# A change to a kernel

A Trainium2 kernel in raw Bass. Each change is traced through the code before it is run; then its result is given, and at the end why.

## The inputs

From the reference program:

~~~python
D_MODEL = 1024
BATCH = 1
SEQ = 128
DEPTH = 1
DEC_BATCH = 1
DEC_SEQ = 512
PAST_LEN = 128
GRID_W = 64
EPS = 1e-6
FOURIER_GROUPS = 8
FOURIER_GROUP_DIM = 128
FOURIER_DIM = FOURIER_GROUPS * FOURIER_GROUP_DIM
D_INNER = 2 * D_MODEL
HEAD_DIM = 64
N_HEADS = D_INNER // HEAD_DIM
N_GROUPS = 4
HEADS_PER_GROUP = N_HEADS // N_GROUPS
D_STATE = 128
GN = N_GROUPS * D_STATE
CONV_DIM = D_INNER + 2 * GN
CONV_W = 5
CHUNK = 128
COL_Z = FOURIER_DIM
COL_XBC = COL_Z + D_INNER
COL_DT = COL_XBC + CONV_DIM
COL_GATE = COL_DT + 2 * N_HEADS
D_IN_PROJ = COL_GATE + 2 * D_MODEL
PEER_HEADS = 8
N_KEYS = 128
N_EXPERTS = N_KEYS * N_KEYS
D_KEY = 256
HALF_KEY = D_KEY // 2
TOPK = 16
TOKEN_BLOCK = 128
kernel_name = 'hybrid_fnet_ssd_peer_diffusion_step'
_drawn_inputs = setup_inputs
def setup_inputs(seed: int = 0) -> dict:
    key = jax.random.key(seed)
    ks = jax.random.split(key, 32)
    f32 = jnp.float32
    nrm = lambda k, shape, s: jax.random.normal(k, shape, f32) * s
    dt0 = jnp.exp(jax.random.uniform(ks[14], (DEPTH, 2, N_HEADS), f32, np.log(1e-3), np.log(1e-1)))
    return {
        'x_prompt': nrm(ks[0], (BATCH, SEQ, D_MODEL), 1.0),
        'x_sample': nrm(ks[1], (DEC_BATCH, DEC_SEQ, D_MODEL), 1.0),
        'state_ssd': nrm(ks[2], (DEC_BATCH, DEPTH, 2, N_HEADS, HEAD_DIM, D_STATE), 0.1),
        'c': nrm(ks[3], (DEC_BATCH, D_MODEL), 1.0),
        'c_ctx': nrm(ks[4], (D_MODEL,), 1.0),
        'w_ada': nrm(ks[5], (DEPTH, D_MODEL, 6 * D_MODEL), 0.3 * D_MODEL ** -0.5),
        'b_ada': nrm(ks[6], (DEPTH, 6 * D_MODEL), 0.02),
        'norm_mix_pre': 1.0 + nrm(ks[7], (DEPTH, D_MODEL), 0.02),
        'norm_mix_post': 1.0 + nrm(ks[8], (DEPTH, D_MODEL), 0.02),
        'norm_ffn_pre': 1.0 + nrm(ks[9], (DEPTH, D_MODEL), 0.02),
        'norm_ffn_post': 1.0 + nrm(ks[10], (DEPTH, D_MODEL), 0.02),
        'w_in': nrm(ks[11], (DEPTH, D_MODEL, D_IN_PROJ), D_MODEL ** -0.5),
        'w_conv': nrm(ks[12], (DEPTH, CONV_W, CONV_DIM), CONV_W ** -0.5),
        'b_conv': nrm(ks[13], (DEPTH, CONV_DIM), 0.02),
        'a_log': jnp.log(jax.random.uniform(ks[15], (DEPTH, 2, N_HEADS), f32, 1.0, 16.0)),
        'dt_bias': dt0 + jnp.log(-jnp.expm1(-dt0)),
        'd_skip': 1.0 + nrm(ks[16], (DEPTH, 2, N_HEADS), 0.1),
        'ssd_norm': 1.0 + nrm(ks[17], (DEPTH, D_INNER), 0.02),
        'w_fourier': nrm(ks[18], (DEPTH, FOURIER_DIM, D_MODEL), FOURIER_DIM ** -0.5),
        'w_ssd_out': nrm(ks[19], (DEPTH, D_INNER, D_MODEL), D_INNER ** -0.5),
        'w_out': nrm(ks[20], (DEPTH, D_MODEL, D_MODEL), D_MODEL ** -0.5),
        'peer_query': nrm(ks[21], (DEPTH, D_MODEL, PEER_HEADS * D_KEY), D_MODEL ** -0.5),
        'peer_sub_keys': nrm(ks[22], (DEPTH, PEER_HEADS, 2, N_KEYS, HALF_KEY), HALF_KEY ** -0.5),
        'peer_u': nrm(ks[23], (DEPTH, N_EXPERTS, D_MODEL), D_MODEL ** -0.5),
        'peer_v': nrm(ks[24], (DEPTH, N_EXPERTS, D_MODEL), D_MODEL ** -0.5),
    }
def setup_inputs(seed=0):
    import zlib
    import numpy as np
    out = dict(_drawn_inputs(seed))
    spreads = {}
    factors = {'state_ssd': 3.555,
     'norm_mix_post': 4.766,
     'norm_ffn_post': 8.0,
     'd_skip': 2.868,
     'ssd_norm': 4.597}
    for name, (base, spread) in spreads.items():
        noise = np.random.default_rng([zlib.crc32(name.encode()), seed]).standard_normal(out[name].shape)
        drawn = base * np.exp(spread * noise) if base else spread * noise
        out[name] = __import__('jax').numpy.asarray(drawn.astype(out[name].dtype))
    for name, factor in factors.items():
        out[name] = (out[name] * factor).astype(out[name].dtype)
    return out
~~~

## The kernel

This version passes the check below. Parts that the changes do not touch are left out, as marked.

~~~python
from contextlib import ExitStack, contextmanager
import numpy as np
import concourse.bass as bass
from concourse import mybir
from concourse.bass import ds
F32 = mybir.dt.float32
BF16 = mybir.dt.bfloat16
U32 = mybir.dt.uint32
U16 = mybir.dt.uint16
I32 = mybir.dt.int32
ACT = mybir.ActivationFunctionType
ALU = mybir.AluOpType
AX = mybir.AxisListType
P = 128
D = 1024
KT = D // P
NT = 5
LAT = (NT - 1) * P
TOK = NT * P
HEADS, HD, NG = 32, 64, 4
HG = HEADS // NG
GC = HG * HD
DI = HEADS * HD
TAPS = 5
COL_Z, COL_X = 1024, 3072
COL_B, COL_C = COL_X + DI, COL_X + DI + NG * P
COL_DT = COL_X + DI + 2 * NG * P
COL_GATE = COL_DT + 2 * HEADS
D_IN = COL_GATE + 2 * D
PH, TOPK, NKEY = 8, 16, 128
EPS = 1e-6
GELU_C, GELU_A = float(np.sqrt(2 / np.pi)), 0.044715
NEG = -1e30
LOWEST = -3.0e38
NS = NT * PH
SH1, SC1, GA1, SH2, SC2, GA2 = range(6)
JOB_ADA, JOB_XBC, JOB_U, JOB_TAIL = 0, 12, 20, 22
CTX, LAT4 = (0,), (1, 2, 3, 4)
STAGES = ("GB0", "SO0", "SO1", "GB1", "SO2", "SO3", "WO0", "WO1")
TAIL = ([("c", n) for n in ("Z0", "Z1", "Z2", "Z3", "FO0", "FO1", "GA0", "GA1") + STAGES]
        + [("c", f"Q{j}") for j in range(4)]
        + [("l", n) for n in ("FO0", "FO1", "GA0", "GA1", "Z0", "Z1", "Z2", "Z3") + STAGES]
        + [("l", f"Q{j}") for j in range(4)])
TILES = {"c": CTX, "l": LAT4}
JOB = {job: JOB_TAIL + i for i, job in enumerate(TAIL)}
def product_numbers():
    q, first = 10, {}
    for who, name in TAIL:
        if name[0] != "Q":
            first[who, name] = q
            q += len(TILES[who])
    return first
Q = product_numbers()
def q_end(who, name):
    return Q[who, name] + len(TILES[who])
def gate_numbers():
    n, first = 0, {}
    for who, name in TAIL:
        if name[:2] in ("Z0", "Z1", "Z2", "Z3", "GA", "SO"):
            first[who, name] = n
            n += len(TILES[who])
    return first
G = gate_numbers()
def g_end(who, name):
    return G[who, name] + len(TILES[who])
SQ_Y = {(0, j): j + 1 for j in range(4)}
SQ_Y.update({(t, j): 8 + 4 * j + t - 1 for j in range(4) for t in LAT4})
SQ_M = {(0, 0): 5, (0, 1): 6}
SQ_X = {0: 7}
WO_ORDER = (3, 4, 1, 2)
for n_, t_ in enumerate(WO_ORDER):
    SQ_M[t_, 0], SQ_M[t_, 1], SQ_X[t_] = 24 + 3 * n_, 25 + 3 * n_, 26 + 3 * n_
ROOT_Y = {"c": 1, "l": 4}
ROOT_M, ROOT_N = {0: 2}, {0: 3}
for n_, t_ in enumerate(WO_ORDER):
    ROOT_M[t_], ROOT_N[t_] = 5 + 2 * n_, 6 + 2 * n_
def out_product(t, j):
    return Q["l", "WO0"] + 2 * WO_ORDER.index(t) + j
def query_unit(half, pair):
    return half + 4 * pair if half < 4 else 2 * half + pair
def unit_user(n):
    half, pair = (n % 4, n // 4) if n < 8 else divmod(n, 2)
    return 2 * (half // 2) + pair
T_NORM1, T_XB, T_YC, T_MC, T_HC, T_YL, T_ML, T_HL = 0, 10, 38, 42, 44, 46, 62, 70
XB_UNITS = 7
EVEN = LAT // 2 + 1
LEAD = 20
CSTEPS = PH * TOPK + LEAD
WITH = {"FO0": (0, 1, 1, 0), "FO1": (4, 4, 4, 4), "GA0": (1, 2, 1, 2), "GA1": (2, 2, 2, 2), "Z0": (2, 2, 2, 2), "Z1": (2, 2, 2, 2),
        "Z2": (2, 2, 2, 2), "Z3": (2, 2, 2, 2), "GB0": (3, 2, 3, 2), "SO0": (3, 2, 3, 2), "SO1": (3, 2, 3, 2),
        "GB1": (3, 3, 3, 3), "SO2": (3, 2, 3, 2), "SO3": (2, 2, 2, 2), "POS": (5, 0, 0, 0),
        "WO0": (1, 1, 1, 1), "WO1": (1, 1, 1, 1)}
TOPS_AT = {2: (2, 3), 14: (4, 5), 26: (6, 7)}
def gates_before():
    at, done, s = {}, 0, 0
    places = [(name, i) for name in WITH if name[:2] != "WO" for i in range(4)]
    for name, i in places + [(name, i) for i in range(4) for name in ("WO0", "WO1")]:
        at[name, i] = []
        while done >= TOPK * (s + 1):
            at[name, i].append(s)
            s += 1
        done += WITH[name][i]
    return at, s, done
GATES, GATES_DONE, STEPS_DONE = gates_before()
PICKS = PH * TOPK
APART, WHOLE = (1, 2), (3, 4)
GATHERED = 3 * PICKS
APART_LEAD = 40
V_ROWS, U_ROWS, LATE_ROWS = (0, 1, 2, 3), (4, 5, 6, 7), (6, 7, 8, 9)
def row_slot(kind, k):
    j = k - PICKS
    if kind == "u":
        if j < 0:
            return U_ROWS[k % 4]
        return (U_ROWS + V_ROWS)[j % 8] if j < 32 else LATE_ROWS[j % 4]
    late = k - (GATHERED - APART_LEAD)
    return V_ROWS[k % 4] if late < 0 else (V_ROWS + LATE_ROWS)[late % 8]
ROW_ORDER = ([row for j in range(PICKS + LEAD) for row in [("u", j)] * (j < PICKS) + [("v", j - LEAD)] * (j >= LEAD)]
             + [row for j in range(2 * PICKS + APART_LEAD)
                for row in [("u", PICKS + j)] * (j < 2 * PICKS) + [("v", PICKS + j - APART_LEAD)] * (j >= APART_LEAD)])
def turns(slots):
    seen, number, before = {}, [], []
    for k, slot in enumerate(slots):
        before.append(seen.get(slot, (0, None))[1])
        seen[slot] = (seen.get(slot, (0, None))[0] + 1, k)
        number.append(seen[slot][0])
    return number, before
ROW_TURN, ROW_BEFORE = turns([row_slot(kind, k) for kind, k in ROW_ORDER])
ROW_NUMBER = {row: n for n, row in enumerate(ROW_ORDER)}
ASTEPS = 2 * PICKS + APART_LEAD
AHEAD_OF_SEARCH = 11
IN_TOP = 4
APART_BESIDE = (0, 0, 6, 6, 8, 8, 8, 8)
APART_TOP_BESIDE = {1: (0, 1), 5: (2, 3)}
APART_EARLY = 32
SOFTMAX_AT = 10
CANDS = TOPK + (TOPK - 1) * TOPK // 2
FEATURES_AT = 58
UNITS = 64
UNIT = 4
HOTS = 2
IN_TABLE = 16
FEATURES = 6
CODE_ROWS = FEATURES * IN_TABLE + 2
IN_BUILD = 44
APART_BUILD = [(u + 1) * IN_BUILD // UNITS - u * IN_BUILD // UNITS for u in range(UNITS)]
APART_BETWEEN = 104
HALF = NKEY // 2
FIRST_ORDER = list(range(0, 32)) + list(range(56, 64)) + list(range(32, 56))
SECOND_ORDER = list(range(HALF))
NSLOT = 6
BLOCKS = ([("u", i) for i in FIRST_ORDER]
          + [blk for i in SECOND_ORDER for blk in (("v", i), ("u", HALF + i))]
          + [("v", HALF + i) for i in SECOND_ORDER])
B_SLOT = ([n % NSLOT for n in range(HALF)] + [n % NSLOT for n in range(2 * HALF)] + [n % NSLOT for n in range(HALF)])
B_TURN, B_BEFORE = turns(B_SLOT)
B_NUMBER = {blk: n for n, blk in enumerate(BLOCKS)}
U_ORDER = FIRST_ORDER + [HALF + i for i in SECOND_ORDER]
S_NUMBER = {i: n for n, i in enumerate(U_ORDER)}
def after_step(n):
    return 16 * n + 24
START_1 = sum(APART_BESIDE) + APART_EARLY
START_BETWEEN = START_1 + sum(APART_BUILD)
START_LAST = START_BETWEEN + APART_BETWEEN
APART_TOP_AT = {46 if n == 4 else 54 if n == 6 else max(16 * n - 18, START_BETWEEN): (n, n + 1) for n in range(4, 2 * PH, 2)}
GATES_FIRST = (20, 36, 51)
def gates_of_apart():
    at = {}
    for n in range(2 * PH):
        step = after_step(n)
        if step + 8 < START_1:
            where = ("first", GATES_FIRST[n])
        elif step < START_BETWEEN:
            where = ("build", max(0, step - START_1) * UNITS // sum(APART_BUILD))
        elif step < START_LAST:
            where = ("between", (step - START_BETWEEN) * HALF // APART_BETWEEN)
        else:
            where = ("last",)
        at.setdefault(where, []).append(PH + n)
    return at
APART_GATES = gates_of_apart()
GROUPS, IN_GROUP = 8, 2 * P // 8
CHUNK = 4
MULT_LAG = 20
def mults_at():
    at = {}
    for n in range(HALF):
        at.setdefault(START_BETWEEN + (MULT_LAG + n) * APART_BETWEEN // HALF, []).append(n)
    return at
MULTS_AT = mults_at()
GATE_BANKS = (6, 7, 0, 1)
CODE_BANKS = ((4, 5), (2, 3))
NORM_STEP = max(PICKS + APART_LEAD, START_LAST)
NORM_TOPS = PH + min((pair[0] for j, pair in APART_TOP_AT.items() if j > NORM_STEP), default=2 * PH)
RESULT_1_AT = NORM_STEP + 8
BESIDE = {2: 3, 5: 4, 8: 5}
THIRDS = (0, 3, 6, KT)
COPY_AT = {u + 1: i for u, i in BESIDE.items()}
CONV_AT = {2: 2, 4: 3, 7: 4}
SILU_AT = {1: 0, 2: 1, 3: 2, 5: 3, 8: 4}
FOURIER_BESIDE = {0: 3, 1: 4, 2: 5, 3: 6, 4: 7, 6: 8, 8: 9}
TURN = (4, 3, 2, 1, 0)
STATES = [(1, 4), (1, 3), (1, 2), (1, 0), (0, 0), (0, 1), (0, 2), (0, 3)]
ADA_JOBS = 4
FIRST_DOT, DOTS_FROM, DOTS_TO, DOT_SLOTS = 16, 24, 32, 3
DOTS_AT = (7, 1)
LATE_DOTS = list(range(40, 48)) + list(range(32, 40)) + list(range(16, 24))
DOTS_BESIDE_Z = (1, 3, 2, 1)
DOTS_BESIDE_FOURIER = (1, 1, 1, 1, 1, 1, 1, 2)
FIRST_BANKS = {1: (6, 5), 3: (1, 0), 5: (1, 0)}
def xbc_banks(g, i):
    return FIRST_BANKS.get(i, (2, 3)) if isinstance(g, int) else (2, 3)
def loaded(n):
    slot, turn = n % 2, n // 2 - JOB_XBC // 2
    extra = 0
    if slot == 1 and n >= JOB_XBC:
        extra = min((n - JOB_XBC) // 2 + 1, NG)
    return 16 * (turn + 1 + extra)
class Chain:
    def __init__(self, eng, sem):
        self.eng, self.sem, self.n, self.marks = eng, sem, 0, 0
    def __call__(self, ins, wait=None):
        ins.then_inc(self.sem, 1)
        self.n, self.marks = self.n + 1, self.marks + 1
        if wait:
            wait(self.eng, self.sem, self.n)
        else:
            self.eng.wait_ge(self.sem, self.n)
    @contextmanager
    def loop(self, count, steps):
        start, before = self.n, self.marks
        with self.eng.Fori(0, count) as i:
            self.n = i * steps + start
            yield i
            assert self.marks - before == steps, (self.marks - before, steps)
        self.n, self.marks = start + count * steps, before + count * steps
def layer_kernel(nc, a, outs):
    y_out, st_out = outs
    with ExitStack() as ctx:
        def sb(name, shape, dt=F32):
            return ctx.enter_context(nc.sbuf_tensor(name, shape, dt))
        def sem(name):
            return ctx.enter_context(nc.semaphore(name))
        bank = [ctx.enter_context(nc.psum_tensor(f"bank{i}", [P, 512], F32)) for i in range(8)]
        shp = sb("shape_consts", [P, 7, P])
        sel = sb("sel_sb", [P, HEADS])
        ident, tri, ones = shp[:, 0, :], [shp[:, 1, :], shp[:, 2, :]], shp[:, 3, :]
        identb = sb("identb", [P, P], BF16)
        maskb = sb("maskb", [P, 2, P], BF16)
        eps = sb("eps", [P, 1])
        cond = sb("cond_sb", [P, KT, 2])
        adab = sb("adab_sb", [P, 48])
        mod = sb("mod", [P, 48, 2])
        norms = sb("norms_sb", [P, 4, KT])
        scl = sb("scl", [P, 4, KT, 2])
        ssdn = sb("ssdn_sb", [P, 16])
        convw = sb("convw_sb", [P, 24, TAPS])
        convb = sb("convb_sb", [P, 24])
        hrow = sb("hrow", [P, 3, 2 * HEADS])
        dsum = sb("dsum", [P, HEADS])
        selb = sb("selb", [P, HEADS], BF16)
        selg = sb("selg", [P, HG], BF16)
        stat = sb("stat", [P, 64])
        pad = sb("pad", [P, 32])
        KB = 256
        arena = sb("arena", [P, 200 * KB])
        def at(kb, n):
            o = int(kb * KB)
            assert o + n <= 200 * KB, (kb, n)
            return arena[:, o:o + n]
        tab = at(189, 7 * NT * 64).rearrange("p (i t h) -> p i t h", i=7, t=NT)
        dt_, dA, ncs, ecs, ecd, dtd, tmp = (tab[:, i] for i in range(7))
        wdt = at(197.75, KT * 64).rearrange("p (k h) -> p k h", k=KT)
        hT = at(0, KT * TOK).rearrange("p (k t) -> p k t", k=KT)
        ring = [at(20 + 16 * s, 16 * KB) for s in range(2)]
        Yf = at(52, NT * DI)
        Y = Yf.rearrange("p (j t c) -> p j t c", j=4, t=NT)
        x0 = at(92, NT * D).rearrange("p (t c) -> p t c", t=NT)
        pos0 = at(112, 4 * D).rearrange("p (t c) -> p t c", t=4)
        adar = at(52, 4 * D)
        ada_buf = ring + [at(kb, 16 * KB) for kb in (129.75, 163)]
        cond_rows = at(72, 2 * D).rearrange("p (c k) -> p c k", c=2)
        dot_rows = [at(80 + 4 * i, D) for i in range(DOT_SLOTS)]
        dot_out = [at(kb, D) for kb in (146, 152.5)]
        cond_rows_2 = [at(kb, D) for kb in (102, 194)]
        dot_rows_2 = [at(kb, D) for kb in (110, 114, 190)]
        dot_out_2 = at(152, D)
        dtT = at(150, TOK)
        xs = at(92, 4 * TOK).rearrange("p (i t) -> p i t", i=4)
        xtok = at(102, NT * GC).rearrange("p (t c) -> p t c", t=NT)
        Btok = at(112, TOK).rearrange("p (t c) -> p t c", t=NT)
        BT, CT = at(114.5, TOK), at(117, TOK)
        cin = at(119.5, 2 * 648).rearrange("p (s c) -> p s c", s=2)
        acc = at(124.625, 2 * 648).rearrange("p (s c) -> p s c", s=2)
        xd = at(129.75, 8 * 512).rearrange("p (s c) -> p s c", s=8)
        Ee = at(145.75, 4 * 512).rearrange("p (s j l) -> p s j l", s=4, j=4)
        Mm = at(153.75, 2 * 512).rearrange("p (s j l) -> p s j l", s=2, j=4)
        H = at(165.75, 8 * 512).rearrange("p (d s c) -> p d s c", d=2, s=4)
        cbT = at(181.75, TOK).rearrange("p (t c) -> p t c", t=NT)
        xD = at(184.25, 512)
        yt = at(186.25, 512)
        csT = at(158, NT * P).bitcast(BF16).rearrange("p (t d l) -> p t d l", t=NT, d=2)
        csb = at(161, NT * 96).bitcast(BF16).rearrange("p (t d k h) -> p t d k h", t=NT, d=2, k=3)
        cst = xs.rearrange("p i t -> p (i t)")[:, 512:1536].rearrange("p (d c) -> p d c", d=2)
        Us = [at(kb, NT * 512).rearrange("p (t c) -> p t c", t=NT) for kb in (92, 119.5)]
        odds = [at(150 + i, EVEN - 2) for i in range(2)]
        FT = at(158, KT * TOK).rearrange("p (k t) -> p k t", k=KT)
        Pq = at(132, 2 * (LAT + 2 * P)).rearrange("p (s t) -> p s t", s=2)
        posm = at(142, 4 * 512).rearrange("p (k t) -> p k t", k=4)
        gt = at(178, 4 * 512).rearrange("p (s c) -> p s c", s=4)
        chm = at(186.5, 3 * P).rearrange("p (i n) -> p i n", i=3)
        dump = [at(139.25, 512), at(198, 512)]
        yTc = at(92, 16 * P).rearrange("p (k t) -> p k t", k=16)
        yTl = [at(kb, 4 * LAT).rearrange("p (k t) -> p k t", k=4) for kb in (158, 54, 64, 74)]
        a_c = at(186, D)
        a_l = at(142, 4 * D).rearrange("p (t c) -> p t c", t=4)
        sBc = at(100, 512)
        sBl = at(102, 4 * 512).rearrange("p (t c) -> p t c", t=4)
        mTc = at(102, KT * P).rearrange("p (k t) -> p k t", k=KT)
        mTl = at(52, KT * LAT).rearrange("p (k t) -> p k t", k=KT)
        mix_c, x1_c, h2c = at(127.25, D), at(110, D), at(114, D)
        mix_l = at(68, 4 * D).rearrange("p (t c) -> p t c", t=4)
        x1_l = at(0, 4 * D).rearrange("p (t c) -> p t c", t=4)
        pos1 = at(142, 4 * D).rearrange("p (t c) -> p t c", t=4)
        rows = [[at(kb, D) for kb in two] for two in ((92, 84), (96, 88), (106, 158), (131.25, 162))]
        h2Tc = at(102, KT * P).rearrange("p (k t) -> p k t", k=KT)
        h2a = at(178, 2 * D).rearrange("p (t c) -> p t c", t=2)
        h2Tp = [at(kb, KT * 2 * P).rearrange("p (k t) -> p k t", k=KT) for kb in (52, 150)]
        keys_l = at(60, 16 * P).rearrange("p (i n) -> p i n", i=16)
        qTl = [at(100 + i, 2 * P) for i in range(8)]
        keys = at(190, 16 * P).rearrange("p (i n) -> p i n", i=16)
        qTc = at(92, 16 * P).rearrange("p (i t) -> p i t", i=16)
        score_c = at(102, 16 * P)
        def y_lhs(t):
            if t == 0:
                return lambda k: yTc[:, k, :]
            return lambda k: yTl[k // 4][:, k % 4, (t - 1) * P:t * P]
        def tile_of_T(all_tiles):
            return lambda t: lambda k: all_tiles[:, k, t * P:(t + 1) * P]
        def m_lhs(t):
            return (lambda k: mTc[:, k, :]) if t == 0 else (lambda k: mTl[:, k, (t - 1) * P:t * P])
        def a_out(t, o):
            return a_c[:, o] if t == 0 else a_l[:, t - 1, o]
        def sB(t, o):
            return sBc[:, o] if t == 0 else sBl[:, t - 1, o]
        def mix(t):
            return mix_c if t == 0 else mix_l[:, t - 1, :]
        def x1(t):
            return x1_c if t == 0 else x1_l[:, t - 1, :]
        def row(kind, t):
            return rows[kind][1 if t else 0]
        score_w = at(76, 2 * 16 * P).rearrange("p (t n) -> p t n", t=2)
        score_a = [at(kb, 2 * P) for kb in (*range(142, 150), *range(158, 162), 127.25, 128.25, 129.25, 130.25)]
        rowbuf = [at(kb, D) for kb in (166, 170, 174, 186, 92, 96, 190, 194, 110, 114)]
        pv_c, pv_a = at(135.25, D), [at(16, D), at(178, D)]
        tables_c = [at(125.75 + 0.5 * i, PICKS) for i in range(3)]
        tables_a = [at(kb, 2 * PICKS) for kb in (198, 199, 108)]
        ij_w = [at(kb, 2 * PICKS).rearrange("p (t n) -> p t n", t=2) for kb in (139.25, 140.25)]
        ij_all = at(139.25, 2 * PICKS).bitcast(BF16).rearrange("p (g n) -> p g n", g=4)
        d_w = at(109, 2 * PICKS).rearrange("p (t n) -> p t n", t=2)
        turned_w = at(131.25, 2 * P)
        features = at(132.25, FEATURES * P).bitcast(BF16).rearrange("p (t f k) -> p t f k", t=2, f=FEATURES)
        squares = at(135.25, 4 * PICKS)
        code_lhs = at(139.25, IN_TABLE * P // 2).bitcast(BF16).rearrange("p (n k) -> p n k", n=IN_TABLE)
        code_rhs = [at(kb, IN_TABLE * P // 2).bitcast(BF16).rearrange("p (g c) -> p g c", c=UNIT * P) for kb in (40, 143.25)]
        hot_i = [at(kb, UNIT * P).rearrange("p (t i) -> p t i", t=UNIT) for kb in (132.25, 134.25)]
# ... lines 367 to 372 left out
        def entries(which, n, count=1):
            first = PICKS
            got = tables_c[which][:, n:n + count] if n < first else tables_a[which][:, n - first:n - first + count]
            return got.bitcast(I32) if which == 0 else got
        IDX, DTAB, WTAB = range(3)
# ... lines 378 to 396 left out
        S = {}
        def s(name):
            if name not in S:
                S[name] = sem(name)
            return S[name]
        NAMES = ("consts_in cond_in cond_rows_in cond_rows_ready x_in pos_in w_free ada_free ada_dots ada_dots_2 cond_rows_2_in cond_rows_2_ready dtT_full dtT_out tr_act tm_full tm_free tr_full tr_free cond_ready ada_rows ada_done coef_ready "
# ... lines 403 to 420 left out
        features_far = nc.dram_tensor("features_far", (P, 2, FEATURES, P), BF16).ap()
        gates_far = nc.dram_tensor("gates_far", (GROUPS, P, HALF * IN_GROUP), F32).ap()
        block = ctx.enter_context(nc.Block())
        win = a["w_in"].rearrange("(k p) n -> p k n", p=P)
        CONSTS = ["shp", "sel", "ada_b", "norms", "ssd_norm", "conv_w", "conv_b", "a_log", "dt_bias", "d_skip"]
        def wait_alone(eng, semaphore, value):
            eng.wait_ge(semaphore, value)
            if not isinstance(value, int):
                eng.sem_inc(s("waited"), 1)
        @block.sync
        def _(sp):
# ... lines 432 to 434 left out
            def load_ada(n):
                dst = ada_buf[n].rearrange("p (k c) -> p k c", k=KT)
                sp.dma_start(dst, wada[:, :, 512 * n:512 * n + 512]).then_inc(ada_in[n], 16)
# ... lines 438 to 460 left out
            def load_group(g):
                load.slot = 0
                load(g * 2 + JOB_XBC, win[:, :, ds(g * GC + COL_X, GC)], GC)
                load.slot = 1
                load(g * 2 + JOB_XBC + 1, win[:, :, ds(g * P + COL_B, P)], P)
                load(g * 2 + JOB_XBC + 1, win[:, :, ds(g * P + COL_C, P)], P, True, off=P)
# ... lines 467 to 477 left out
            def load_u():
                load(JOB_U, win[:, :, 0:512], 512)
                load(JOB_U + 1, win[:, :, 512:1024], 512)
# ... lines 481 to 570 left out
            half_rhs = IN_TABLE * P // 2
            sp.wait_ge(s("s_full"), max(n + 1 for n in range(HALF) if B_SLOT[n] == 5))
            sp.dma_start(at(40, half_rhs)[0:CODE_ROWS], a["code"][:, 0:half_rhs]).then_inc(s("code_in"), 16)
            sp.wait_ge(s("topk_done"), PH + 6)
# ... lines 575 to 594 left out
            def need(n):
                pe.wait_ge(w_in[n % 2], loaded(n))
# ... lines 597 to 692 left out
                def beside(i):
                    xbc_tile(g + 1, i) if overlap else fourier_tile(i)
# ... lines 695 to 876 left out
            def turn_y(j):
                for i, t in enumerate(LAT4):
                    pe.wait_ge(s("gt_used"), G["l", f"Z{j}"] + i + 1)
                    transpose_unit(T_YL + 4 * j + i, [Y[:, j, t, i2 * P:(i2 + 1) * P] for i2 in range(4)])
# ... lines 881 to 976 left out
            def turn_tables():
                pe.wait_ge(s("gw_done"), 1)
                for t in range(2):
                    last = nc.tensor.transpose(bank[7][:, t * P:(t + 1) * P], d_w[:, t, :], ident)
                last.then_inc(s("tw_full"), 1)
# ... lines 982 to 1029 left out
        def _(act):
            A = nc.scalar.activation
# ... lines 1032 to 1034 left out
            def take_ada(n):
                act.wait_ge(s("ada_free"), n + 1)
                A(adar[0:2, 512 * n:512 * n + 512], bank[n % 2][0:2, :], ACT.Copy).then_inc(s("ada_rows"), 1)
# ... lines 1038 to 1091 left out
            def take(q, dst, func, cols=512, **kw):
                act.wait_ge(s("tm_full"), q + 1)
                A(dst, bank[q % 5][:, 0:cols], func, **kw).then_inc(s("tm_free"), 1)
# ... lines 1095 to 1141 left out
            def gate(who, name, i, func):
                n = G[who, name] + i
                if n >= 4:
                    act.wait_ge(s("gt_used"), n - 3)
                take(Q[who, name] + i, gt[:, n % 4, :], func)
            def square(n, src, col, dst=None):
                if n >= 3:
                    act.wait_ge(s("sq_done"), n - 2)
                A(dump[n % 2] if dst is None else dst, src, ACT.Square, accum_out=stat[:, col:col + 1]).then_inc(s("sq_done"), 1)
            def root(cols, n):
                act.wait_ge(s("var"), n)
                A(stat[:, cols], stat[:, cols], ACT.Sqrt).then_inc(s("std"), 1)
            def square_y(t, j):
                act.wait_ge(s("gt_used"), G["l" if t else "c", f"Z{j}"] + (t if t else 1))
                square(SQ_Y[t, j], Y[:, j, t, :], 10 + 4 * t + j)
# ... lines 1157 to 1174 left out
            def square_x1(t):
                act.wait_ge(s("x1_done"), WO_ORDER.index(t) + 2 if t else 1)
                square(SQ_X[t], x1(t), 51 + t, mix(t))
# ... lines 1178 to 1188 left out
            def between(who, name, i):
                if who == "l":
                    for item in GATES.get((name, i), []):
                        gates(item)
# ... lines 1193 to 1198 left out
            def turned_l(j):
                if j:
                    act.wait_ge(s("sq_done"), SQ_Y[4, j - 1])
                for i in range(4):
                    turned(T_YL + 4 * j + i, yTl[j][:, :, i * P:(i + 1) * P], j)
            def take_turned(u, dst):
                act.wait_ge(s("tr_full"), u + 1)
                A(dst, bank[5 + u % 2][:, :].rearrange("p (k t) -> p k t", k=4), ACT.Copy).then_inc(s("tr_free"), 1)
# ... lines 1207 to 1219 left out
            def take_odd(f):
                act.wait_ge(s("d2_full"), f + 1)
                if f >= 2:
                    act.wait_ge(s("d2_free"), f - 1)
                A(odds[f % 2], bank[f % 2][:, EVEN:LAT], ACT.Copy).then_inc(s("d2_act"), 1)
# ... lines 1225 to 1311 left out
            def norms_of(n):
                t = WO_ORDER[n]
                root(slice(46 + t, 47 + t), ROOT_M[t])
                square_x1(t)
                root(slice(51 + t, 52 + t), ROOT_N[t])
# ... lines 1317 to 1340 left out
            def tile_norm(n, src, out):
                ch(A(out, src, ACT.Square, accum_out=pstat[:, n, 0:1]))
                A(pstat[:, n, 1:2], pstat[:, n, 0:1], ACT.Sqrt, bias=eps[:], scale=1.0 / D).then_inc(s("pv_done"), 1)
            yv = y_out.rearrange("(t p) c -> p t c", p=P)
            def store(t, turn):
                act.wait_ge(s("out_ready"), turn)
                nc.scalar.dma_start(yv[:, t, :], x1(t)).then_inc(s("out_done"), 16)
# ... lines 1348 to 1447 left out
        def _(pool):
            TT = nc.gpsimd.tensor_tensor
# ... lines 1450 to 1470 left out
                def x_skip(c):
                    wait_alone(pool, s("y_free"), g * NT + c + 1)
                    TT(xD.rearrange("p (r w) -> p r w", r=HG), x8[c],
                       dsum[:, ds(g * HG, HG)].unsqueeze(2).broadcast_to([P, HG, HD]),
                       ALU.mult).then_inc(s("xD_ready"), 1)
# ... lines 1476 to 1486 left out
            def row_free(kind, k):
                before = ROW_BEFORE[ROW_NUMBER[kind, k]]
                if before is not None:
                    kind_before, k_before = ROW_ORDER[before]
                    pool.wait_ge(s("u_used" if kind_before == "u" else "vc_used"), k_before + 1)
# ... lines 1492 to 1532 left out
            def load_gates(c):
                if c >= 2:
                    pool.wait_ge(s("gm_done"), CHUNK * (c - 1))
                nc.gpsimd.dma_start(gates_in[c % 2], far[:, :, CHUNK * c:CHUNK * c + CHUNK, :]).then_inc(gates_sem[c % 2], 16)
            def gate_block(n):
                pool.wait_ge(s("s_out"), HALF + n + 1)
                pool.wait_ge(gates_sem[n // CHUNK % 2], 16 * (n // CHUNK // 2 + 1))
                part = Aw[:, n, :].rearrange("p (g t) -> p g t", g=GROUPS)
                TT(part, part, gates_in[n // CHUNK % 2][:, :, n % CHUNK, :], ALU.mult).then_inc(s("gm_done"), 1)
            rows_of_apart(START_BETWEEN - START_1)
            for j in range(START_BETWEEN, ASTEPS):
                rows_of_apart(1)
                if j == START_BETWEEN + 12:
                    for q in range(2):
                        pool.wait_ge(staged_out[q], 8 * GROUPS)
# ... lines 1548 to 1554 left out
        def _(dve):
            for nm in ("y_free",):
                dve.nop().then_inc(s(nm), 1)
            V = nc.vector
            TT, TS, STT, CP = V.tensor_tensor, V.tensor_scalar, V.scalar_tensor_tensor, V.tensor_copy
            ch = Chain(dve, s("dve"))
            def rstd(cols, n, std_sem, var_sem, turn=1):
                TS(cols, cols, 1.0 / n, EPS, ALU.mult, ALU.add).then_inc(s(var_sem), 1)
                dve.wait_ge(s(std_sem), turn)
# ... lines 1564 to 1579 left out
            def modulation(b, first, end):
                ch(TT(mod[:, first:end], bank[b][:, 0:2 * (end - first)].rearrange("p (m c) -> p m c", c=2),
                      adab[:, first:end].unsqueeze(2).broadcast_to([P, end - first, 2]), ALU.add))
            def one_plus(i, m, n):
                return STT(scl[:, i], mod[:, m * 8:m * 8 + 8, :], 1.0, norms[:, n, :].unsqueeze(2).broadcast_to([P, KT, 2]),
                           ALU.add, ALU.mult)
# ... lines 1586 to 1616 left out
            STT(tmp, v, -1.0, v, ALU.mult, ALU.min).then_inc(s("v_ready"), 1)
            TS(dt_, v, 0.0, None, ALU.max)
            ch(TS(hrow[:, 0, :], hrow[:, 0, :], -1.0, None, ALU.mult))
            dve.wait_ge(s("softp"), 1)
# ... lines 1621 to 1717 left out
            def add_bias(first, end):
                ch(TT(mod[:, first:end], mod[:, first:end], adab[:, first:end].unsqueeze(2).broadcast_to([P, end - first, 2]),
                      ALU.add))
            def times_norm(i, m, n):
                return TT(scl[:, i], mod[:, m * 8:m * 8 + 8, :], norms[:, n, :].unsqueeze(2).broadcast_to([P, KT, 2]), ALU.mult)
# ... lines 1723 to 1754 left out
            def rstd(cols, n, turn):
                TS(cols, cols, 1.0 / n, EPS, ALU.mult, ALU.add).then_inc(s("var"), 1)
                dve.wait_ge(s("std"), turn)
                ch(V.reciprocal(cols, cols))
            def rstd_y(first, end, turn):
                dve.wait_ge(s("sq_done"), max(SQ_Y[t, 3] for t in range(first, end)))
                cols = stat[:, 30 + first:30 + end]
                ch(V.tensor_reduce(cols, stat[:, 10 + 4 * first:10 + 4 * end].rearrange("p (t j) -> p t j", j=4), AX.X, ALU.add))
                TS(cols, cols, 1.0 / DI, EPS, ALU.mult, ALU.add).then_inc(s("var"), 1)
                dve.wait_ge(s("std"), turn)
                V.reciprocal(cols, cols).then_inc(s("rstdy"), 1)
# ... lines 1766 to 1773 left out
            def make_h2(t, tmp_, dst):
                dve.wait_ge(s("sq_done"), SQ_X[t])
                rstd(stat[:, 51 + t:52 + t], D, ROOT_N[t])
                ch(STT(tmp_, x1(t), stat[:, 51 + t:52 + t], row(1, t), ALU.mult, ALU.mult))
                TT(dst, tmp_, row(2, t), ALU.add).then_inc(s("h2_ready"), 1)
            def best16(vals, idx, src, src2):
                ch(V.max(vals[:, 0:8], src))
                V.max_index(idx[:, 0:8], vals[:, 0:8], src)
                ch(V.match_replace(src2, vals[:, 0:8], src, LOWEST))
                ch(V.max(vals[:, 8:16], src2))
                ch(V.max_index(idx[:, 8:16], vals[:, 8:16], src2))
            def scores_of(item):
# ... lines 1786 to 1793 left out
            def top(*items, step=None, inside=0):
                n = len(items)
                pauses = 2 * n
                at_pause = iter([(k + 1) * inside // pauses - k * inside // pauses for k in range(pauses)])
                def pause():
                    for _ in range(next(at_pause)):
                        step()
                views = [x[:, 0:2 * n * TOPK].rearrange("p (h q k) -> p h q k", h=2, q=n) for x in (v16s, i16s, tijs, picks)]
                v16, i16, tij, pick = views
                flat = lambda x: x[:, 0:2 * n * TOPK].rearrange("p (g k) -> p g k", g=2 * n)
                tv, tp = (x[:, 0:n * TOPK].rearrange("p (q k) -> p q k", q=n) for x in (tvs, tps))
                cand = cands[:, 0:CANDS * n].rearrange("p (q c) -> p q c", q=n)
                later = cand[:, :, TOPK:].rearrange("p q (a b) -> p q a b", b=TOPK // 2)
                for q, item in enumerate(items):
                    src = scores_of(item)
                    for half in range(2):
                        best16(v16[:, half, q, :], i16[:, half, q, :], src[:, half, :], sw2[:, half, :])
                    pause()
                TT(flat(i16fs), flat(i16s), key_place.unsqueeze(1).broadcast_to([P, 2 * n, TOPK]), ALU.add)
                TT(cand[:, :, 0:TOPK], v16[:, 1], v16[:, 0, :, 0:1].broadcast_to([P, n, TOPK]), ALU.add)
                ch(TT(later, v16[:, 0, :, 1:].unsqueeze(3).broadcast_to([P, n, TOPK - 1, TOPK // 2]),
                      v16[:, 1, :, 0:TOPK // 2].unsqueeze(2).broadcast_to([P, n, TOPK - 1, TOPK // 2]), ALU.add))
                for q in range(n):
                    best16(tv[:, q, :], tp[:, q, :], cand[:, q, :], cand2[:, 0:CANDS])
                    pause()
                place, in_row, doubled = (x[:, 0:n * TOPK] for x in (tps, tijs, doubles))
                ch(TS(in_row, place, TOPK // 2 - 1, None, ALU.bitwise_and))
                ch(STT(doubled, place, 2.0, in_row, ALU.mult, ALU.subtract))
                ch(STT(place, doubled, float(-TOPK), place, ALU.add, ALU.max))
                t, h = divmod(items[0], PH)
                over = (d_w[:, :, TOPK * h:TOPK * h + TOPK] if t in WHOLE else
                        entries(DTAB, items[0] * TOPK, n * TOPK).rearrange("p (q k) -> p q k", q=n))
                TT(over, tv, tv[:, :, 0:1].broadcast_to([P, n, TOPK]), ALU.subtract)
                ch(TT(tij, tp.unsqueeze(1).broadcast_to([P, 2, n, TOPK]), masks[:].unsqueeze(2).broadcast_to([P, 2, n, TOPK]),
                      ALU.bitwise_and))
                twice = tij16s[:, 0:4 * n * TOPK].rearrange("p (h q c) -> p h q c", h=2, c=2)
                ch(TT(twice, tijs[:, 0:2 * n * TOPK].rearrange("p (h q) -> p h q", h=2).unsqueeze(3).broadcast_to([P, 2, n * TOPK, 2]),
                      shifts.unsqueeze(2).unsqueeze(3).broadcast_to([P, 2, n * TOPK, 2]), ALU.mult))
                e4 = cands[:, 0:256 * n].bitcast(U16).rearrange("p (g k m) -> p g k m", g=2 * n, m=TOPK)
                by_two = [P, 2 * n, TOPK, TOPK // 2, 2]
                ch(TT(e4.rearrange("p g k (m c) -> p g k m c", c=2),
                      flat(i16fs).rearrange("p g (m c) -> p g m c", c=2).unsqueeze(2).broadcast_to(by_two),
                      tij16s[:, 0:4 * n * TOPK].rearrange("p (g k c) -> p g k c", g=2 * n, c=2).unsqueeze(3).broadcast_to(by_two),
                      ALU.bitwise_xor))
                if t in WHOLE:
                    V.tensor_reduce(ij_all[:, :, TOPK * h:TOPK * h + TOPK], e4, AX.X, ALU.min).then_inc(s("topw_done"), n)
                else:
                    ch(V.tensor_reduce(flat(picks), e4, AX.X, ALU.min))
                    half = picks[:, 0:n * TOPK], picks[:, n * TOPK:2 * n * TOPK]
                    STT(entries(IDX, items[0] * TOPK, n * TOPK), half[0], float(NKEY), half[1],
                        ALU.mult, ALU.add).then_inc(s("topk_done"), n)
# ... lines 1845 to 1848 left out
                dve.wait_ge(row_in[slot], 16 * ROW_TURN[ROW_NUMBER["u", k]])
                V.tensor_tensor_reduce(out=rowbuf[slot], in0=rowbuf[slot], in1=h2c if item < PH else h2a[:, item // PH - 1, :],
                                       scale=1.0, scalar=0.0, op0=ALU.mult, op1=ALU.add, accum_out=to).then_inc(s("u_used"), 1)
            def weights(item):
                dve.wait_ge(s("ge_done"), item + 1)
                if item < PH:
                    ch(V.reciprocal(erec, esum))
                    STT(entries(WTAB, item * TOPK, TOPK), ge, erec, ex, ALU.mult, ALU.mult).then_inc(s("w_done"), 1)
                else:
                    w = entries(WTAB, item * TOPK, TOPK)
                    ch(V.reciprocal(erec, esum_a[:, item - PH:item - PH + 1]))
                    ch(STT(w, w, erec, entries(DTAB, item * TOPK, TOPK), ALU.mult, ALU.mult))
            def v_add(k):
                slot, w = row_slot("v", k), entries(WTAB, k)
                pv = pv_c if k < PICKS else pv_a[k // PICKS - 1]
                dve.wait_ge(row_in[slot], 16 * ROW_TURN[ROW_NUMBER["v", k]])
                if k % PICKS == 0:
                    TS(pv, rowbuf[slot], w, None, ALU.mult).then_inc(s("vc_used"), 1)
                else:
                    dve.wait_ge(s("vc_used"), k)
                    STT(pv, rowbuf[slot], w, pv, ALU.mult, ALU.add).then_inc(s("vc_used"), 1)
            def context_step(j):
                if j < PH * TOPK:
                    u_dot(j)
                if LEAD - 1 <= j < CSTEPS - 1 and j % TOPK == LEAD - 1 - TOPK:
                    weights(j // TOPK - 1)
                    dve.wait_ge(s("w_done"), j // TOPK)
                if j >= LEAD:
                    v_add(j - LEAD)
                if j in TOPS_AT:
                    top(*TOPS_AT[j], step=next_context, inside=IN_TOP)
            steps = iter(range(CSTEPS))
            context = {"done": 0, "due": 0}
            def next_context():
                j = next(steps, None)
                context["done"] += 1
                if j is not None:
                    context_step(j)
            def context_steps(n):
                context["due"] += n
                while context["done"] < context["due"]:
                    next_context()
            def beside(who, name, i):
                if who == "l":
                    context_steps(WITH[name][i])
            dots_left = iter(enumerate(LATE_DOTS))
            def late_dots(count):
                for n, m in [next(dots_left) for _ in range(count)]:
                    dve.wait_ge(dot_2_in[n % DOT_SLOTS], 16 * (n // DOT_SLOTS + 1))
                    dve.wait_ge(s("ada_dots_2"), n)
                    for c in range(2):
                        to = (dot_out_2, dot_rows_2[n % DOT_SLOTS])[c]
                        last = V.tensor_tensor_reduce(out=to, in0=dot_rows_2[n % DOT_SLOTS], in1=cond_rows_2[c], scale=1.0,
                                                      scalar=0.0, op0=ALU.mult, op1=ALU.add, accum_out=mod[:, m, c:c + 1])
                    last.then_inc(s("ada_dots_2"), 1)
                    if n == 7:
                        dve.wait_ge(s("ada_dots_2"), 8)
                        add_bias(40, 48)
                        times_norm(3, GA2, 3).then_inc(s("coef_ready"), 1)
                    if n == 15:
                        dve.wait_ge(s("ada_dots_2"), 16)
                        add_bias(32, 40)
                        one_plus(1, SC2, 2).then_inc(s("coef_ready"), 1)
                    if n == 23:
                        dve.wait_ge(s("ada_dots_2"), 24)
                        add_bias(16, 24)
                        times_norm(2, GA1, 1).then_inc(s("coef_ready"), 1)
            dve.wait_ge(s("y_free"), NG * NT + 1)
            for j in range(4):
                times_z("c", j)
                if j == 0:
                    dve.wait_ge(s("cond_rows_2_ready"), 1)
                late_dots(DOTS_BESIDE_Z[j])
            def put_fourier(f):
                b, ft = bank[f % 2], FT[:, f, P:TOK]
                even, odd = b[:, 1:EVEN - 1], odds[f % 2]
                dve.wait_ge(s("d2_act"), f + 1)
                TT(ft[:, 1:EVEN - 1], even, odd, ALU.subtract)
                TT(ft[:, EVEN:LAT][:, ::-1], even, odd, ALU.add)
                CP(ft[:, 0:EVEN:EVEN - 1], b[:, 0:EVEN:EVEN - 1])
                CP(FT[:, f, 0:P], bank[2 + f % 2][:, 0:P]).then_inc(s("d2_free"), 1)
            for f in range(KT):
                dve.wait_ge(s("d1_full"), f + 1)
                if f >= 2:
                    dve.wait_ge(s("d2_full"), f - 1)
                CP(Pq[:, f % 2, LAT:], bank[(7, 4)[f % 2]][:, 0:2 * P]).then_inc(s("d1_dve"), 1)
                if f:
                    put_fourier(f - 1)
                if f < KT - 1:
                    late_dots(DOTS_BESIDE_FOURIER[f])
            put_fourier(KT - 1)
            late_dots(DOTS_BESIDE_FOURIER[KT - 1] + 8)
            rstd_y(0, 1, ROOT_Y["c"])
            for j in range(2):
                times_ga("c", j)
            for j in range(4):
                merge("c", f"SO{j}")
            dve.wait_ge(s("x1c_in"), 16)
            dve.wait_ge(s("row_free"), 4)
            add_mix(0)
            dve.wait_ge(s("row_free"), 6)
            make_h2(0, mix_c, h2c)
            dve.wait_ge(s("sc_free"), 4)
            TS(key_place, shp[:, 6, 0:TOPK], float(NKEY), None, ALU.mult)
            V.memset(shifts[:, 0:1], float(NKEY // TOPK))
            V.memset(shifts[:, 1:2], float(NKEY))
            V.memset(masks[:, 0, :], TOPK * (TOPK - 1))
            ch(V.memset(masks[:, 1, :], TOPK - 1))
            top(0)
            top(1)
            for j in range(2):
                for i in range(4):
                    beside("l", f"FO{j}", i)
            for j in range(2):
                times_ga("l", j)
            for j in range(4):
                times_z("l", j)
            rstd_y(1, NT, ROOT_Y["l"])
            for i in range(4):
                beside("l", "GB0", i)
            merge("l", "SO0")
            merge("l", "SO1")
            for i in range(4):
                beside("l", "GB1", i)
            merge("l", "SO2")
            merge("l", "SO3")
            beside("l", "POS", 0)
            dve.wait_ge(s("x1_in"), 16)
            dve.wait_ge(s("pos1_in"), 16)
            for t in LAT4:
                last = TT(x1(t), x1(t), pos1[:, t - 1, :], ALU.add)
            ch(last)
            dve.wait_ge(s("row_free"), 16)
            for n, t in enumerate(WO_ORDER):
                beside("l", "WO0", n)
                add_mix(t)
                beside("l", "WO1", n)
                make_h2(t, mix(t), h2a[:, t - 1, :] if t in APART else mix(t))
            asteps = iter(range(ASTEPS))
            apart = {"done": 0, "due": 0}
            def next_apart():
                j = next(asteps, None)
                apart["done"] += 1
                if j is None:
                    return
                if j < 2 * PICKS:
                    u_dot(PICKS + j)
                if j >= APART_LEAD:
                    if j % TOPK == APART_LEAD % TOPK:
                        weights(PH + (j - APART_LEAD) // TOPK)
                    v_add(PICKS + j - APART_LEAD)
                if j in APART_TOP_AT:
                    if APART_TOP_AT[j][0] == NORM_TOPS - PH:
                        dve.wait_ge(s("pv_done"), 2)
                    top(*(PH + n for n in APART_TOP_AT[j]), step=next_apart, inside=IN_TOP)
                if j == ASTEPS - 8:
                    results_whole()
                if j == RESULT_1_AT:
                    result(1, pv_a[0], row(3, 1), 2, 1)
            def apart_steps(n):
                apart["due"] += n
                while apart["done"] < apart["due"]:
                    next_apart()
            def result(t, pv, gain, done, n):
                dve.wait_ge(s("pv_done"), done)
                ch(V.reciprocal(pstat[:, n, 2:3], pstat[:, n, 1:2]))
                ch(STT(pv, pv, pstat[:, n, 2:3], gain, ALU.mult, ALU.mult))
                TT(x1(t), pv, x1(t), ALU.add).then_inc(s("out_ready"), 1)
            def results_whole():
                for t in WHOLE:
                    dve.wait_ge(s("pv_done"), 2 + t)
                    ch(V.reciprocal(pstat[:, t, 2:3], pstat[:, t, 3:4]))
                    for half in range(2):
                        part = slice(512 * half, 512 * half + 512)
                        ch(STT(pv_a[0][:, part], bank[2 * (t - 3) + half][:, :], pstat[:, t, 2:3], row(3, 1)[:, part],
                               ALU.mult, ALU.mult))
                    TT(x1(t), pv_a[0], x1(t), ALU.add).then_inc(s("out_ready"), 1)
            def weigh_whole():
                dve.wait_ge(s("ew_done"), 1)
                by_head = d_w.rearrange("p t (h k) -> p (t h) k", h=PH)
                ch(V.tensor_reduce(sums_w, by_head, AX.X, ALU.add))
                ch(V.reciprocal(sums_w, sums_w))
                TT(by_head, by_head, sums_w.unsqueeze(2).broadcast_to([P, 2 * PH, TOPK]), ALU.mult).then_inc(s("gw_done"), 1)
            def gate_unit(u):
                dve.wait_ge(s("gs_staged"), u + 1)
                if u == 0:
                    dve.wait_ge(s("s_out"), HALF)
                part = Aw[:, :, UNIT * u:UNIT * u + UNIT]
                TT(part, part, bank[GATE_BANKS[u % 4]][:, :].rearrange("p (t i) -> p i t", t=UNIT)[:, 0:HALF, :],
                   ALU.mult).then_inc(s("g_done"), 1)
            def build():
                for u in range(UNITS):
                    apart_steps(APART_BUILD[u])
                    gate_unit(u)
            context_steps(AHEAD_OF_SEARCH)
            for h in range(PH):
                apart["due"] += APART_BESIDE[h]
                top(3 * PH + h, 4 * PH + h, step=next_apart, inside=apart["due"] - apart["done"])
                if h in APART_TOP_BESIDE:
                    top(*(PH + n for n in APART_TOP_BESIDE[h]))
                if h == 5:
                    result(0, pv_c, row(3, 0), 1, 0)
            dve.wait_ge(s("topw_done"), 2 * PH)
            all_ij = ij_all.rearrange("p g k -> p (g k)")
            TT(squares, all_ij, all_ij, ALU.mult).then_inc(s("squares_done"), 1)
            apart_steps(SOFTMAX_AT)
            weigh_whole()
            dve.wait_ge(s("high_done"), 1)
            by_index = features.rearrange("p t (w c) k -> p w t c k", w=2)
            TT(by_index[:, :, :, 2, :], squares.rearrange("p (w t k) -> p w t k", w=2, t=2), by_index[:, :, :, 1, :],
               ALU.subtract).then_inc(s("features_done"), 1)
            apart_steps(APART_EARLY - SOFTMAX_AT)
            build()
            apart_steps(ASTEPS)
            result(2, pv_a[1], row(3, 1), 7, 2)
def shape_constants():
    f = np.float32
    i = np.arange(P)
    shp = np.zeros((P, 7, P), f)
    shp[:, 0] = np.eye(P)
    shp[:, 1] = i[:, None] <= i[None, :]
    shp[:, 2] = i[:, None] >= i[None, :]
    shp[:, 3] = 1
    shp[:, 6] = i[None, :]
    sel = np.where((i[:, None] < 96) & (i[:, None] % HEADS == np.arange(HEADS)[None, :]), -1.0, 0.0).astype(f)
    shp[:, 4] = np.where(i[:, None] <= i[None, :], 0, NEG)
    shp[:, 5] = np.where(i[:, None] >= i[None, :], 0, NEG)
    ang = 2 * np.pi * ((i[:, None] * i[None, :]) % P) / P
    chm = np.stack([np.cos(ang), np.sin(ang), -np.sin(ang)], 1) / np.sqrt(P)
    l = np.arange(LAT)
    angl = 2 * np.pi * ((l[:, None] * l[None, :]) % LAT) / LAT
    quarter = D // 4
    omega = (1.0 / (f(10000.0) ** (np.arange(quarter, dtype=f) / f(quarter)))).astype(f)
    ar = (l // 64).astype(f)[:, None] * omega
    ac = (l % 64).astype(f)[:, None] * omega
    pos = np.concatenate([np.sin(ar), np.cos(ar), np.sin(ac), np.cos(ac)], -1)
    return {"shp": shp, "sel": sel, "chm": chm.astype(f), "posm": (np.concatenate([np.cos(angl)[:, :EVEN], np.sin(angl)[:, 1:EVEN - 1]], 1) / np.sqrt(LAT)).astype(f),
            "pos": pos.astype(f)}
def code_table():
    f = np.float32
    x = np.arange(P)
    high = -((x * x) // P) * P
    rows = np.stack([2 * x, -np.ones(P), -np.ones(P)])
    of = np.zeros((2, CODE_ROWS, IN_TABLE, P), f)
    for w in range(2):
        for c in range(3):
            for g in range(IN_TABLE):
                of[w, IN_TABLE * (3 * w + c) + g, g] = rows[c]
        of[w, CODE_ROWS - 2], of[w, CODE_ROWS - 1] = high, 1 - x * x - high
    ones = np.ones((CODE_ROWS, IN_TABLE * P), f)
    table = np.concatenate([of[0].reshape(CODE_ROWS, -1), of[1].reshape(CODE_ROWS, -1), ones], 1)
    bits = table.view(np.uint32) >> 16
    return (bits[:, 0::2] | (bits[:, 1::2] << 16)).astype(np.uint32).view(f)
def layout(i):
    cols = lambda v, n: np.ascontiguousarray(np.asarray(v).reshape(n, P).T)
    i = {k: np.asarray(v) for k, v in i.items()}
    out = dict(shape_constants())
    out["code"] = code_table()
    out["x"] = np.concatenate([i["x_prompt"][0], i["x_sample"][0]], 0)
    out["cond"] = np.stack([cols(i["c_ctx"], KT), cols(i["c"][0], KT)], -1)
    out["cond_rows"] = np.concatenate([i["c_ctx"].reshape(D), i["c"][0].reshape(D)])
    out["w_ada_t"] = i["w_ada"][0][:, FIRST_DOT * P:48 * P].T
    out["ada_b"] = cols(i["b_ada"][0], 48)
    out["norms"] = np.stack([cols(i[n][0], KT) for n in
                             ("norm_mix_pre", "norm_mix_post", "norm_ffn_pre", "norm_ffn_post")], 1)
    out["ssd_norm"] = cols(i["ssd_norm"][0], 16)
    out["conv_w"] = i["w_conv"][0].reshape(TAPS, 24, P).transpose(2, 1, 0)
    out["conv_b"] = cols(i["b_conv"][0], 24)
    for n in ("a_log", "dt_bias", "d_skip"):
        out[n] = i[n].reshape(2 * HEADS)
    out["state"] = i["state_ssd"][0, 0].reshape(2, DI, P).transpose(0, 2, 1)
    for n in ("w_ada", "w_in", "w_fourier", "w_ssd_out", "w_out"):
        out[n] = i[n][0]
    out["w_query"] = i["peer_query"][0]
    out["keys"] = i["peer_sub_keys"][0].reshape(16, P, P).transpose(2, 0, 1)
    out["peer_u"], out["peer_v"] = i["peer_u"][0], i["peer_v"][0]
    out["peer_ut"] = i["peer_u"][0].reshape(NKEY, NKEY, KT, P).transpose(0, 3, 2, 1).reshape(NKEY, P, KT * NKEY)
    return {k: np.ascontiguousarray(v) for k, v in out.items()}
def kernel(**inputs):
    import concourse.bacc as bacc
    from concourse.bass_utils import run_bass_kernel_spmd
    arrays = layout(inputs)
    nc = bacc.Bacc("TRN2", target_bir_lowering=False, num_devices=1)
    args = {k: nc.dram_tensor(f"in_{k}", v.shape, mybir.dt.from_np(v.dtype), kind="ExternalInput").ap()
            for k, v in arrays.items()}
    outs = (nc.dram_tensor("y_out", (TOK, D), F32, kind="ExternalOutput").ap(),
            nc.dram_tensor("state_out", (2, P, DI), F32, kind="ExternalOutput").ap())
    layer_kernel(nc, args, outs)
    r = run_bass_kernel_spmd(nc, [{f"in_{k}": v for k, v in arrays.items()}], core_ids=[0]).results[0]
    y, st = np.asarray(r["y_out"]), np.asarray(r["state_out"])
    return (y[0:P].reshape(1, P, D), y[P:].reshape(1, LAT, D),
            np.ascontiguousarray(st.transpose(0, 2, 1)).reshape(1, 1, 2, HEADS, HD, P))
~~~

## The check

Each version is built for the chip and then run in the instruction-level simulator with its race detector on. The run must end, and the outputs must be finite and agree with the reference within bounds. A version can fail by a data race, a semaphore race, a deadlock, NaN or inf, wrong values, a read of memory that it has not written, or a refusal by the build. The simulator fills memory that was never written with NaN and refuses most reads of bytes that still belong to an earlier tile.

## Change 1, to the kernel above

~~~diff
--- before.py
+++ after.py
@@ -130,8 +130,8 @@
 ASTEPS = 2 * PICKS + APART_LEAD
 AHEAD_OF_SEARCH = 11
 IN_TOP = 4
-APART_BESIDE = (0, 0, 6, 6, 8, 8, 8, 8)
-APART_TOP_BESIDE = {1: (0, 1), 5: (2, 3)}
+APART_BESIDE = (0, 5, 6, 7, 8, 8, 8, 8)
+APART_TOP_BESIDE = {0: (0, 1), 3: (2, 3)}
 APART_EARLY = 32
 SOFTMAX_AT = 10
 CANDS = TOPK + (TOPK - 1) * TOPK // 2
@@ -142,7 +142,7 @@
 IN_TABLE = 16
 FEATURES = 6
 CODE_ROWS = FEATURES * IN_TABLE + 2
-IN_BUILD = 44
+IN_BUILD = 38
 APART_BUILD = [(u + 1) * IN_BUILD // UNITS - u * IN_BUILD // UNITS for u in range(UNITS)]
 APART_BETWEEN = 104
 HALF = NKEY // 2
@@ -162,8 +162,8 @@
 START_1 = sum(APART_BESIDE) + APART_EARLY
 START_BETWEEN = START_1 + sum(APART_BUILD)
 START_LAST = START_BETWEEN + APART_BETWEEN
-APART_TOP_AT = {46 if n == 4 else 54 if n == 6 else max(16 * n - 18, START_BETWEEN): (n, n + 1) for n in range(4, 2 * PH, 2)}
-GATES_FIRST = (20, 36, 51)
+APART_TOP_AT = {52 if n == 4 else 60 if n == 6 else max(16 * n - 18, START_BETWEEN): (n, n + 1) for n in range(4, 2 * PH, 2)}
+GATES_FIRST = (12, 30, 45, 60)
 def gates_of_apart():
     at = {}
     for n in range(2 * PH):
@@ -2046,7 +2046,7 @@
                 top(3 * PH + h, 4 * PH + h, step=next_apart, inside=apart["due"] - apart["done"])
                 if h in APART_TOP_BESIDE:
                     top(*(PH + n for n in APART_TOP_BESIDE[h]))
-                if h == 5:
+                if h == 4:
                     result(0, pv_c, row(3, 0), 1, 0)
             dve.wait_ge(s("topw_done"), 2 * PH)
             all_ij = ij_all.rearrange("p g k -> p (g k)")
~~~

### Trace

1. The hunks in order.
   - `APART_BESIDE` and `APART_TOP_BESIDE`: how many `next_apart` steps run inside each whole-tile `top`, and after which `h` apart items 0 to 3 are searched. This touches `topk_done`, `u_used`, `vc_used`, `tables_a`, `score_a` and row slots.
   - `IN_BUILD` 44 to 38: steps spread over the 64 build units.
   - `APART_TOP_AT` 46/54 to 52/60, and `GATES_FIRST` (20, 36, 51) to (12, 30, 45, 60): step keys, and positions of gate work on ScalarE.
   - `result(0, ...)` from `h == 5` to `h == 4`: `pv_c`, `x1_c`, `out_ready`.

2. Constants. The sum of `APART_BESIDE` goes from 44 to 50, so `START_1` = 82 (was 76). `START_BETWEEN` = 82 + 38 = 120 and `START_LAST` = 224, both unchanged. `NORM_STEP`, `NORM_TOPS`, `MULTS_AT` and `RESULT_1_AT` keep their values.

3. Does `GATES_FIRST[n]` run off its end? `step + 8 < START_1` gives 32, 48, 64 and 80 below 82 for n = 0 to 3, and 96 fails for n = 4. Four entries are needed and four exist. Then n = 4 (step 88) maps to build 6*64//38 = 10, n = 5 (104) to build 22*64//38 = 37, and n = 6 (120) to between 0. All keys lie inside their loops.

4. Is an item's table written before its rows are consumed? Steps finished after h = 0..7 are 0, 5, 11, 18, 26, 34, 42, 50. Items 0 and 1 are searched after h = 0 and step 0 runs in h = 1. Items 2 and 3 come after h = 3 at 18 steps done, and step 32 needs them. Items 4 and 5 come at step 52 for step 64, items 6 and 7 at 60 for step 96, and 8 and 9 at 120 for 128. Each precedes its use.

5. Can a nested `top` destroy the shared `v16s`, `cands` or `picks`? `top(..., step=next_apart, ...)` in the h loop runs steps 0 to 49, while the first key is 52. The call at 52 nests 53 to 56; the call at 60 nests 61 to 64. Neither meets another key.

6. Does the first write of `tables_a` at 198 and 199 meet `dump[1]` at 198? ScalarE squares write `dump`, and `make_h2` waits `sq_done` up to `SQ_X[2]` = 35, the last number, before the h loop. Moving the search from h = 1 to h = 0 stays behind that wait.

7. The code load at 143.25 to 147.25 covers `score_a[1..5]`. `sp.wait_ge(s("topk_done"), PH + 6)` still means items 0 to 5: the additions are 2, 2, 2 in the same order. Step 52 is in the `SOFTMAX_AT` segment (50 to 59), as 46 was in 44 to 53. Step 60 opens the next segment, as 54 did.

8. Do the rows reuse `x1_c` too early? `LATE_ROWS` reaches 110 at j = 34 and 114 at j = 35, both in h = 6. `result(0)` now ends h = 4, earlier than before. The gather's wait on the store is in `rows_of_apart`, left out. The result is available: 137 + 11 = 148 context steps precede the h loop, so `vc_used` is at 128 and `pv_done` 1 can be produced. `h2c` has had its last dot there too.

9. Can ScalarE and VectorE wait in a circle? Gate 0 (trip 12) needs step 15, in h = 3. Gate 1 (trip 30) needs step 31, in h = 5, after `result(0)` waits `pv_done`. Gate 2 (trip 45) needs step 47, in h = 7, past the row that needs `x1_c` stored. The trip holding `tile_norm(0)` is left out. VectorE waits `ge_done` for PH at step 40 (gate 0) and for PH + 1 at step 56 (gate 1); both gates need earlier steps only.

10. Gate 3 is new before the build: trip 60 needs step 63, beyond `weigh_whole()` with `ew_done` and the wait on `high_done`. Would ScalarE owe those after trip 60? `FEATURES_AT = 58` precedes 60, which fits features being made first, but the loop is left out. No printed line places either producer after trip 60.

11. Build: step 88 needs gate 3, already issued. Step 104 comes at u = 38, since 39*38//64 = 23, and gate 4 sits at unit 10. Gate 5 at unit 37 needs step 95, reached at u = 23. No cycle follows.

12. Slot reuse is recomputed by `turns` from `ROW_ORDER`, which did not change; `v_add` for 128 starts at step 40 under `row_in`. `pv_a[0]` at 16 KB lies clear of `x1_l` (0 to 16) and `ring` (from 20).

13. No fault follows from the printed lines. The riskiest move is gate 3 at trip 60, whose VectorE steps stand behind `dve.wait_ge(s("high_done"), 1)`; `FEATURES_AT = 58` is the line that best closes it. The remaining doubt is a deadlock through ScalarE's order. The forecast is a pass.

Verdict before the run: it passes the check (chance of passing: 73 in 100).

### Result

The version passed the check.

## Why change 1 passed

A near version deadlocked:

~~~text
DeadlockException: Deadlock detected!
simulate(): machine quiescent with 46 timeline(s) still parked — deadlock:
  core 0 I-11304: parked on SemWait { wait: SyncWait { sync_type: semaphore, id: 190, ant_name: Some("topk_done"), wait_mode: sem_ge_imm, wait_value: Some(17), wait_reg: None }, receive_overhead_ns: 8 }
  core 0 I-17047: parked on SemWait { wait: SyncWait { sync_type: semaphore, id: 239, ant_name: Some("row_slot6_in"), wait_mode: sem_ge_imm, wait_value: Some(976), wait_reg: None }, receive_overhead_ns: 7 }
[cut]
~~~

From that version to this one:

~~~diff
--- before.py
+++ after.py
@@ -143,5 +143,5 @@
 FEATURES = 6
 CODE_ROWS = FEATURES * IN_TABLE + 2
-IN_BUILD = 44
+IN_BUILD = 38
 APART_BUILD = [(u + 1) * IN_BUILD // UNITS - u * IN_BUILD // UNITS for u in range(UNITS)]
 APART_BETWEEN = 104
~~~

Of the apart searches with steps nested inside them, the tightest is the `top` for apart items 8 and 9. `u_dot` at step 128 is the first to need item 8's indices, and `top` raises `topk_done` only at its end. Meanwhile its pauses run `IN_TOP = 4` more steps. With `IN_BUILD = 38`, `START_BETWEEN` = 50 + 32 + 38 = 120, so `max(16 * n - 18, START_BETWEEN)` for n = 8 gives 120. The nested steps are 121 to 124, all short of 128.

The near version keeps 44 with the new `APART_BESIDE`, giving 50 + 32 + 44 = 126. Its nested steps are 127 to 130, and step 128 runs inside the very search that must supply its index.

The message fits. Waiting for `topk_done` 17 means eight context items plus apart items 0 to 8. `row_slot6_in` at 976 is turn 61. Slot 6 is used 32 times by context u rows, 4 times for j < 32 and 24 times for j = 32 to 124; turn 61 is therefore j = 128, step 128. The first wait is likely Pool's gather and the second VectorE's `dve.wait_ge(row_in[slot], ...)`; the message does not name the engines.

The deciding rule comes from the code and is confirmed by the message: a nested step must not need what its enclosing search has yet to publish.

On a chip. No chip run of this version is shown, and a pass in the simulator leaves that open.

The trace in hindsight. The forecast was right. The deciding fact is half in step 2 ("`START_BETWEEN` = 82 + 38 = 120") and half in step 4 ("8 and 9 at 120 for 128"). What is missing is the nested range of that call: step 5 worked out only the calls at 52 and 60, and only against other keys, so 121 to 124 against 128 was never set down. Step 13 named gate 3 as the riskiest move; the tight margin was the call at 120. Steps 8, 9 and 10 rest partly on left-out ScalarE and Pool lines; the pass settles those doubts for the simulator.

To carry over. When step counts that place a search are retuned, add the steps nested inside that search to its start and check that the last of them stays below the first step that uses the search's own result.
